# A change to a kernel

A Trainium2 kernel in Tile. Each change is traced through the code before it is run; then its result is given, and at the end why.

## The inputs

From the reference program:

~~~python
D_MODEL = 1024
BATCH = 1
SEQ = 1024
DEPTH = 1
HEAD_DIM = 64
MIX_WIDTH = D_MODEL
N_FOX_HEADS = MIX_WIDTH // (2 * HEAD_DIM)
N_SWA_HEADS = MIX_WIDTH // (2 * HEAD_DIM)
N_SWA_KV_HEADS = 2
SWA_GROUP = N_SWA_HEADS // N_SWA_KV_HEADS
WINDOW = 128
Q_BLOCK = 128
ROPE_THETA = 10000.0
N_MEM = 256
N_XATTN_HEADS = 4
XATTN_HEAD_DIM = D_MODEL // N_XATTN_HEADS
N_GROUPS = 4
EXPERTS_PER_GROUP = 8
N_EXPERTS = N_GROUPS * EXPERTS_PER_GROUP
TOP_K_IN_GROUP = 2
D_EXPERT = 512
ROW_BLOCK = 128
LN_EPS = 1e-5
FOX_W = N_FOX_HEADS * HEAD_DIM
SWA_Q_W = N_SWA_HEADS * HEAD_DIM
SWA_KV_W = N_SWA_KV_HEADS * HEAD_DIM
IN_SIZES = (FOX_W, FOX_W, FOX_W, N_FOX_HEADS, SWA_Q_W, SWA_KV_W, SWA_KV_W)
IN_PROJ_W = sum(IN_SIZES)
kernel_name = 'hybrid_fox_swa_sink_hmoe_deepnorm'
~~~

The reference program's inputs, by name, type and shape:

~~~text
x: float32 [1, 1024, 1024]
mem: float32 [1, 256, 1024]
positions: int32 [1, 1024]
w_in: float32 [1, 1024, 2312]
b_forget: float32 [1, 8]
sinks: float32 [1, 8]
w_mix_out: float32 [1, 1024, 1024]
ln_mix_g: float32 [1, 1024]
ln_mix_b: float32 [1, 1024]
w_xq: float32 [1, 1024, 1024]
w_xkv: float32 [1, 1024, 2048]
w_xout: float32 [1, 1024, 1024]
ln_x_g: float32 [1, 1024]
ln_x_b: float32 [1, 1024]
w_route_group: float32 [1, 1024, 4]
b_route_group: float32 [1, 4]
w_route_expert: float32 [1, 4, 1024, 8]
b_route_expert: float32 [1, 4, 8]
w_exp_gate: float32 [1, 32, 1024, 512]
w_exp_up: float32 [1, 32, 1024, 512]
w_exp_down: float32 [1, 32, 512, 1024]
ln_ffn_g: float32 [1, 1024]
ln_ffn_b: float32 [1, 1024]
~~~

## The kernel

This version passes the check below. Parts that the changes do not touch are left out, as marked.

~~~python
import math
from contextlib import ExitStack
import numpy as np
import concourse.bass as bass
import concourse.tile as tile
from concourse import mybir
from concourse._compat import with_exitstack
F32 = mybir.dt.float32
F32R = mybir.dt.float32r
BF16 = mybir.dt.bfloat16
I32 = mybir.dt.int32
U32 = mybir.dt.uint32
AF = mybir.ActivationFunctionType
OP = mybir.AluOpType
AX = mybir.AxisListType
P = 128
T = 1024
NT = T // P
D = 1024
ND = D // P
NEXP = 32
DE = 512
NEG = -1.0e30
ALPHA = 2.0 ** 0.25
EPS = 1e-5
GSC = 2.0 / ALPHA
SLOTS_A = 19
SLOTS = 27
CAPE = 1024
# ... lines 30 to 41 left out
def layer(ctx, tc, xT, x, memT, pos, wqk, wv, wf, wsq, wskv, b_forget, sinks, w_out, g1, b1,
          wxkv, wxqT, wxo, g2, b2, gb2, wr, br, wgu, wd, g3, b3, invf, out, dbg=None):
    nc = tc.nc
    consts = ctx.enter_context(tc.tile_pool(name="consts", bufs=1))
    sm = ctx.enter_context(tc.tile_pool(name="small", bufs=2))
    dr = ctx.enter_context(tc.tile_pool(name="dr", bufs=1, space=bass.MemoryType.DRAM))
    pools = ExitStack()
    ps = pools.enter_context(tc.tile_pool(name="ps", bufs=1, space=bass.MemoryType.PSUM))
    psS = pools.enter_context(tc.tile_pool(name="psS", bufs=1, space=bass.MemoryType.PSUM))
    blk = ExitStack()
    s4p = ctx.enter_context(tc.tile_pool(name="s4", bufs=SLOTS))
    r0p = ctx.enter_context(tc.tile_pool(name="r0p", bufs=NR))
# ... lines 54 to 59 left out
    def s4(name, shape=(P, 1024), dt=F32):
        if name in LOWS:
            nlow[name] = nlow.get(name, 0) + 1
            if nlow[name] <= NR:
                return r0p.tile(list(shape), dt, tag="r0", name=name)
        if name in LONG:
            return s4a.tile(list(shape), dt, tag="s4a", name=name)
        return s4p.tile(list(shape), dt, tag="s4", name=name)
    def pw1(name, shape=(P, 512), dt=F32):
        return ps.tile(list(shape), dt, tag="w", name=name, bufs=4)
    def pS(name, shape=(P, 1024)):
        return psS.tile(list(shape), F32, tag="S", name=name, bufs=2)
# ... lines 72 to 80 left out
    class Stream:
        def __init__(self, name, srcs, shape, ahead=2):
            self.name, self.srcs, self.shape, self.ahead = name, srcs, list(shape), ahead
            self.raw, self.hl = {}, {}
            self.nl = self.ns = 0
        def load(self, n):
            while self.nl < min(n, len(self.srcs)):
                r = s4(self.name + "r", self.shape)
# ... lines 89 to 91 left out
        def split(self, n):
            self.load(n)
            while self.ns < min(n, len(self.srcs)):
                hi, lo = s4(self.name + "h", self.shape, F32R), s4(self.name + "l", self.shape, F32R)
# ... lines 96 to 98 left out
        def get(self, i, pre=1):
            self.split(i + 1)
            self.load(i + 1 + self.ahead)
# ... lines 102 to 111 left out
    def drain(g):
        for _ in g:
            pass
    def bcast(name, src, pool=None, n=D, q=None):
        v_ = s4(name, (P, n)) if pool is None else pool.tile([P, n], F32, name=name)
        (q or nc.gpsimd).dma_start(v_, bass.AP(tensor=src.tensor, offset=src.offset, ap=[[0, P], [1, n]]))
        return v_
    oT_d = dr.tile([NT, P, ND, P], F32, name="oT_d")
    h1_d = dr.tile([T, D], F32, name="h1_d")
    h2_d = dr.tile([T, D], F32, name="h2_d")
    c_d = dr.tile([8, T], F32, name="c_d")
    y_d = dr.tile([2 * T, D], F32, name="y_d")
    xr, kvr = [], []
    wf_sb = consts.tile([P, ND, 32], F32, name="wf_sb")
    nc.vector.memset(wf_sb, 0.0)
    for k in range(ND):
# ... lines 128 to 132 left out
        if k == 0:
            for a in range(2):
                nc.sync.dma_start(r[:, 512 * a:512 * a + 512], xT[0][:, 512 * a:512 * a + 512])
                ks = slice(a, 1 + 3 * a)
# ... lines 137 to 142 left out
    bf_sb = bcast("bf_sb", b_forget, consts, 8)
    jp = s4("jp", (P, P), I32)
    nc.gpsimd.iota(jp, pattern=[[1, P]], base=0, channel_multiplier=-1)
    identF = consts.tile([P, P], F32, name="identF")
    nc.vector.tensor_scalar(identF, jp, 0.0, None, op0=OP.is_equal)
    identR = consts.tile([P, P], F32R, name="identR")
    nc.vector.tensor_copy(identR, identF)
    identB = consts.tile([P, P], BF16, name="identB")
    nc.vector.tensor_copy(identB, identF)
    low = consts.tile([P, P], BF16, name="low")
    nc.vector.tensor_scalar(low, jp, 0.0, None, op0=OP.is_gt)
    onesB = consts.tile([P, P], BF16, name="onesB")
    nc.vector.memset(onesB, 1.0)
    upto = consts.tile([P, P], F32, name="upto")
    nc.vector.tensor_scalar(upto, jp, 0.0, None, op0=OP.is_ge)
    onesF = consts.tile([P, P], F32, name="onesF")
    nc.vector.memset(onesF, 1.0)
    causal = consts.tile([P, P], BF16, name="causal")
    nc.vector.tensor_scalar(causal, jp, 0.0, -NEG, op0=OP.is_gt, op1=OP.mult)
    sel = consts.tile([P, 8], F32, name="sel")
# ... lines 163 to 174 left out
    ME = [Stream("mem", [memT[a] for a in range(2)], (P, 4, 256))
          for _ in range(2)]
# ... lines 177 to 179 left out
    pi = consts.tile([P, NT], I32, name="pi")
    nc.gpsimd.dma_start(pi, pos)
    iv = consts.tile([P, 32], F32, name="iv")
    nc.gpsimd.dma_start(iv, bass.AP(tensor=invf.tensor, offset=invf.offset, ap=[[0, P], [1, 32]]))
    sinkB = consts.tile([P, 8], F32, name="sinkB")
    nc.gpsimd.dma_start(sinkB, bass.AP(tensor=sinks.tensor, offset=sinks.offset, ap=[[0, P], [1, 8]]))
    nsink = consts.tile([P, 8], F32, name="nsink")
    pf_ = consts.tile([P, NT], F32, name="pf_")
    def rotary():
# ... lines 189 to 198 left out
        nc.vector.tensor_scalar(kk, ang, 1.0 / (2 * math.pi), magic, op0=OP.mult, op1=OP.add)
        nc.vector.tensor_scalar(kk, kk, magic, None, op0=OP.subtract)
        nc.vector.scalar_tensor_tensor(rr, kk, -c1, ang, op0=OP.mult, op1=OP.add)
        nc.vector.scalar_tensor_tensor(rr, kk, -c2_, rr, op0=OP.mult, op1=OP.add)
        nc.vector.scalar_tensor_tensor(rr, kk, -c3, rr, op0=OP.mult, op1=OP.add)
# ... lines 204 to 209 left out
        nc.vector.tensor_scalar(cosT, kk, -2.0, 1.0, op0=OP.mult, op1=OP.add)
# ... lines 211 to 219 left out
    KV = [pS("pkv", (P, 4, 256)) for _ in range(2)]
    pf = [pw1("pf") for _ in range(2)]
    xh, xl, wk_h, wk_l = [], [], [], []
    for k in range(ND):
# ... lines 224 to 230 left out
        if k == 0:
            for a in range(2):
                c, ks = slice(512 * a, 512 * a + 512), slice(a, 1 + 3 * a)
# ... lines 234 to 239 left out
        for t in range(NT):
            ts = slice(t * P, t * P + P)
# ... lines 242 to 250 left out
        if k >= 4:
            SQ.load(k - 3)
# ... lines 253 to 256 left out
    WV.load(2)
    KH = [s4("KH", dt=F32R) for _ in range(2)]
    KL = [s4("KL", dt=F32R) for _ in range(2)]
    Vs = s4("Vs", (P, NT, P))
    def rope_(o, z, n, t):
# ... lines 262 to 264 left out
        cb = cosT[:, t, None, :].to_broadcast([P, 2 * n, 32])
        sb = sinT[:, t, None, :].to_broadcast([P, n, 32])
        nc.vector.tensor_mul(o.rearrange("p (h d) -> p h d", d=32), z.rearrange("p (h d) -> p h d", d=32), cb)
# ... lines 268 to 271 left out
    def k_rope(b):
        src = KV[b]
        tl = slice(4 * b, 4 * b + 4)
# ... lines 275 to 277 left out
        cb, sb = [m[:, tl, None, :].to_broadcast([P, 4, 2, 32]) for m in (cosT, sinT)]
        for a in range(2):
            za = src[:, :, 0:128].rearrange("p t (h a d) -> p t h a d", a=2, d=32)[:, :, :, a]
            nc.vector.tensor_mul(kt[:, :, :, a], za, cb)
# ... lines 282 to 284 left out
        nk = [s4("nk", (P, 4, 2, 2, 64), F32R) for _ in range(2)]
# ... lines 286 to 291 left out
    def k_flip(b, nk):
        ts = slice(4 * b * P, (4 * b + 4) * P)
# ... lines 294 to 305 left out
    def q_proj(t):
        pz = pw1("pz")
        ts = slice(t * P, t * P + P)
# ... lines 309 to 332 left out
    def v_proj(half, t):
# ... lines 334 to 336 left out
        ts = slice(t * P, t * P + P)
# ... lines 338 to 342 left out
    def swa_main():
        st = {}
        def score(t, g):
            if g == 0:
                q_flip(t)
            keys = slice(max(t - 1, 0) * P, max(t - 1, 0) * P + 256)
# ... lines 349 to 355 left out
        def soft1(t, g):
            S = st[t, g]
            m_ = sm.tile([P, 4], F32, name="m_")
            for j in range(4):
                nc.vector.tensor_tensor_reduce(S[:, j], S[:, j], maskW if t else mask0, scale=1.0, scalar=-3.0e38,
                                               op0=OP.add, op1=OP.max, accum_out=m_[:, j:j + 1])
            nc.vector.scalar_tensor_tensor(m_, m_, -1.0, nsink[:, 4 * g:4 * g + 4], op0=OP.mult, op1=OP.min)
            es = sm.tile([P, 4], F32, name="es")
            nc.vector.tensor_sub(es, m_, nsink[:, 4 * g:4 * g + 4])
            nc.scalar.activation(es, es, AF.Exp)
            l_ = sm.tile([P, 4], F32, name="l_")
# ... lines 367 to 389 left out
        def value(t):
# ... lines 391 to 396 left out
            o_ = sm.tile([P, 4, P], F32, name="osw", tag="o2k")
            nc.scalar.activation(o_.rearrange("p a b -> p (a b)"), av, AF.Copy)
            nc.gpsimd.dma_start(oT_d[t][:, 4:8, :], o_)
# ... lines 400 to 423 left out
    def fill1():
# ... lines 425 to 429 left out
        QK.load(2)
# ... lines 431 to 437 left out
    def forget(g):
# ... lines 439 to 444 left out
        z, e_, u, ln, d_, lf, pre = [fg[:, a] for a in range(7)]
# ... lines 446 to 448 left out
        nc.vector.tensor_scalar(u, e_, 1.0, None, op0=OP.add)
        nc.scalar.activation(ln, u, AF.Ln)
        nc.vector.tensor_scalar(d_, u, -1.0, None, op0=OP.add)
# ... lines 452 to 454 left out
        nc.vector.tensor_sub(ln, ln, d_)
        nc.vector.scalar_tensor_tensor(lf, z, 0.0, ln, op0=OP.min, op1=OP.subtract)
# ... lines 457 to 459 left out
        fox_c.extend((lf, pre))
    fox_c = []
    def run_sums():
# ... lines 463 to 466 left out
        cs1 = sm.tile([P, 8 * NT], F32, name="cs1")
# ... lines 468 to 470 left out
        cs2 = sm.tile([8 * NT, P], F32, name="cs2")
        nc.vector.tensor_copy(cs2, pt)
        nc.gpsimd.dma_start(c_d.rearrange("h (t p) -> (h t) p", p=P), cs2)
    def fox_proj(p, res):
        QS = []
        hi, lo = QK.get(2 * p)
        for n in range(2):
            pq = pw1("pq")
            c = slice(n * 512, n * 512 + 512)
# ... lines 480 to 483 left out
            for h in range(2):
                r0, o0 = 64 * h, 64 * (1 - h)
                nc.scalar.activation(qs[r0:r0 + 64, h], pq[r0:r0 + 64], AF.Copy, scale=-0.125)
                nc.vector.scalar_tensor_tensor(qs[o0:o0 + 64, h], pq[r0:r0 + 64], -0.125,
                                               f(qs[r0:r0 + 64, h]), op0=OP.mult, op1=OP.subtract)
            QS.append(qs)
        KS = [s4("KS", (P, T), F32R) for _ in range(2)]
        K2 = s4("K2", (P, T), F32R)
        hi, lo = QK.get(2 * p + 1)
        for n in range(2):
            pq = pw1("pk2")
            c = slice(n * 512, n * 512 + 512)
# ... lines 496 to 498 left out
            for h in range(2):
                r0, o0 = 64 * h, 64 * (1 - h)
                nc.scalar.activation(KS[h][r0:r0 + 64, c], pq[r0:r0 + 64], AF.Copy)
                nc.scalar.activation(KS[h][o0:o0 + 64, c], pq[r0:r0 + 64], AF.Copy)
                nc.vector.tensor_sub(K2[r0:r0 + 64, c], pq[r0:r0 + 64], f(KS[h][r0:r0 + 64, c]))
        CB = [bcast("cB", c_d[2 * p + h, :]) for h in range(2)]
        res.append((QS, KS, K2, CB))
    def fox_main(p, QS, KS, K2, CB, scale):
        st, PT = {}, {}
        def score(i, h):
            n = (i + 1) * P
            qc = slice((i % 4) * P, (i % 4) * P + P)
            r0 = 64 * h
            S = pS("S")
            q = QS[i // 4]
            for c0 in range(0, n, 512):
                w = max(min(512, n - c0), 256)
                cs = slice(c0, c0 + w)
                last = c0 + 512 >= n
                mm(S[:, cs], q[:, h, qc], KS[h][:, cs], start=True, stop=False, skip_group_check=True)
                mm(S[:, cs], q[r0:r0 + 64, h, qc], K2[r0:r0 + 64, cs], start=False, stop=not last,
                   skip_group_check=True)
                if last:
                    mm(S[:, i * P:n], identB, causal, start=False, stop=True, skip_group_check=True)
            m_ = sm.tile([P, 1], F32, name="fm")
            nc.vector.tensor_tensor_reduce(S[:, 0:n], S[:, 0:n], CB[h][:, 0:n], scale=1.0, scalar=3.0e38,
                                           op0=OP.add, op1=OP.min, accum_out=m_)
            p_ = s4("Pf")
            l_ = sm.tile([P, 1], F32, name="fl")
# ... lines 528 to 534 left out
        def flip(i, h):
            p_, _ = st.pop((i, h))
# ... lines 537 to 550 left out
        def value(i2):
# ... lines 552 to 562 left out
            o_ = sm.tile([P, 2, P], F32, name="ofx", tag="o2k")
            nc.scalar.activation(o_.rearrange("p a b -> p (a b)"), av, AF.Copy)
            nc.gpsimd.dma_start(oT_d[2 * i2:2 * i2 + 2, :, p, :].rearrange("t p c -> p t c"), o_)
# ... lines 566 to 600 left out
    for p in range(4):
        if p < 3:
            fl = fox_proj(p + 1, res)
        else:
            ME[0].load(2)
            WK.load(2)
# ... lines 607 to 610 left out
    nhalf = consts.tile([P, 1], F32, name="nhalf")
    nc.vector.memset(nhalf, -0.5)
    def norm1(y, res_, o):
        nc.vector.scalar_tensor_tensor(o, res_, ALPHA, y, op0=OP.mult, op1=OP.add)
        st6 = sm.tile([P, 2, 6], F32, name="st6")
        for a in range(2):
            nc.vector.bn_stats(st6[:, a], o[:, a * 512:a * 512 + 512])
        mv = sm.tile([P, 2], F32, name="mv")
        nc.vector.bn_aggr(mv, st6)
        rs = sm.tile([P, 1], F32, name="rs")
        nc.gpsimd.tensor_scalar(rs, mv[:, 1:2], EPS, None, op0=OP.add)
        nc.gpsimd.tensor_tensor(rs, rs, nhalf, op=OP.pow)
        return mv, rs
    def norm2(t_, mv, rs, g, b, o):
        nc.vector.scalar_tensor_tensor(t_, t_, mv[:, 0:1], g, op0=OP.subtract, op1=OP.mult)
        nc.vector.scalar_tensor_tensor(o, t_, rs, b, op0=OP.mult, op1=OP.add)
# ... lines 627 to 660 left out
    def out_main():
# ... lines 662 to 665 left out
        for t in range(NT):
            oh, ol = o_hl.pop(t)
            py = pS("py")
            for k in range(ND):
                wh, wl = wo[k]
                for n in range(2):
                    c = slice(n * 512, n * 512 + 512)
# ... lines 673 to 682 left out
            mv, rs = norm1(py, raw_x.pop(t), h1)
            norm2(h1, mv, rs, g1v, b1v, h1)
# ... lines 685 to 687 left out
    XQ.load(2)
    drain(out_main())
    Ah, Al = {}, {}
    def a_main():
        for h in range(4):
# ... lines 693 to 695 left out
            for f2 in range(4):
                pa = pw1("pa", (P, 2, 256))
                for ff in range(2):
                    fs_ = slice((2 * f2 + ff) * P, (2 * f2 + ff + 1) * P)
# ... lines 700 to 705 left out
                hs = slice(256 * (h % 2), 256 * (h % 2) + 256)
# ... lines 707 to 709 left out
    for _ in range(7):
# ... lines 711 to 726 left out
    for t in range(NT):
        for r in (2 * t, 2 * t + 1):
            nc.gpsimd.dma_start(y_d[r * P:r * P + P, :], zero)
# ... lines 730 to 733 left out
        for k in range(ND):
            for n in range(2):
                c = slice(n * 512, n * 512 + 512)
                mm3(S2[:, c], a_[:, k], b_[:, k], Ah[k // 2, n][:, k % 2], Al[k // 2, n][:, k % 2], k == 0, k == ND - 1)
        m_ = sm.tile([P, 4], F32, name="xm")
        nc.vector.tensor_reduce(m_, S, axis=AX.X, op=OP.max)
        nc.vector.tensor_scalar(m_, m_, -0.0625, None, op0=OP.mult)
        p_ = s4("Px", (P, 4, 256))
        l_ = sm.tile([P, 4], F32, name="xl_")
# ... lines 743 to 749 left out
        if t == NT - 3:
            ME[1].load(2)
        if t == NT - 2:
            WVm.load(2)
# ... lines 754 to 756 left out
    def b_main():
        m_ = [ME[1].get(0), ME[1].get(1)]
        for h in range(4):
            vh, vl = s4("vh", (P, 2, 256), F32R), s4("vl", (P, 2, 256), F32R)
            for c in range(2):
                hi, lo = WVm.get(2 * h + c)
                if c == 0:
                    XO.load(2 * h + 2)
# ... lines 765 to 773 left out
            for mb in range(2):
                ms = slice(mb * P, mb * P + P)
                for n in range(2):
                    cs = slice(n * 512, n * 512 + 512)
# ... lines 778 to 791 left out
    gb_sb = consts.tile([P, 2, ND], F32, name="gb_sb")
    nc.gpsimd.dma_start(gb_sb, gb2)
    br40 = consts.tile([P, 40], F32, name="br40")
    nc.vector.memset(br40[:, 4:8], 2.0 * NEG)
    for a, c, n in ((0, 0, 4), (4, 8, 32)):
        nc.gpsimd.dma_start(br40[:, c:c + n], bass.AP(tensor=br.tensor, offset=br.offset + a, ap=[[0, P], [1, n]]))
    wg = consts.tile([P, ND, 80], F32, name="wg")
# ... lines 799 to 806 left out
    csn = consts.tile([P, 40], F32, name="csn")
    nc.vector.tensor_scalar(csn, pgb[:, 0:40], -1.0, None, op0=OP.mult)
    nc.vector.tensor_add(br40, br40, pgb[:, 40:80])
    i36 = consts.tile([P, 36], I32, name="i36")
    nc.gpsimd.iota(i36, pattern=[[1, 36]], base=0, channel_multiplier=0)
    base = consts.tile([P, 36], F32, name="base")
    nc.vector.tensor_scalar(base[:, 0:4], i36[:, 0:4], 1024.0, None, op0=OP.mult)
    nc.vector.tensor_scalar(base[:, 4:36], i36[:, 4:36], -4.0, 1024.0, op0=OP.add, op1=OP.mult)
    tok = consts.tile([P, NT], I32, name="tok")
    nc.gpsimd.iota(tok, pattern=[[P, NT]], base=0, channel_multiplier=1)
    M36 = consts.tile([P, NT, 36], BF16, name="M36")
    Mc = consts.tile([P, NT + 1, 36], BF16, name="Mc")
    nc.vector.memset(Mc[:, 0], 0.0)
    prow = consts.tile([P, NT, 8], I32, name="prow")
    nc.vector.memset(prow, 0)
    far = s4("far", (P, 512), I32)
    nc.vector.memset(far, FAR)
    asg = consts.tile([P, NT, 2, 2], I32, name="asg")
    for c in range(2):
        nc.gpsimd.iota(asg[:, :, c, 0], pattern=[[2 * P, NT]], base=c, channel_multiplier=2)
# ... lines 827 to 835 stand in the diff
    io1 = consts.tile([P, P], BF16, name="io1")
    nc.vector.tensor_copy(io1, io_i)
    tokc = consts.tile([P, NT, 2], BF16, name="tokc")
    nc.gpsimd.iota(io_i[:, 0:NT], pattern=[[0, NT]], base=0, channel_multiplier=1)
    nc.vector.tensor_copy(tokc[:, :, 0], io_i[:, 0:NT])
    nc.gpsimd.iota(io_i[:, 0:NT], pattern=[[1, NT]], base=0, channel_multiplier=0)
    nc.vector.tensor_copy(tokc[:, :, 1], io_i[:, 0:NT])
    acc2 = consts.tile([P, 2, 2], F32, name="acc2")
    nc.vector.memset(acc2, 0.0)
    xg2 = []
    def first_rows():
        ig = consts.tile([P, 2], I32, name="ig")
        nc.vector.scalar_tensor_tensor(ig, acc2[:, :, 1], float(P), acc2[:, :, 0], op0=OP.mult, op1=OP.add)
        for c in range(2):
            x_ = s4("xg")
            i_ = nc.gpsimd.indirect_dma_start(
                out=x_, out_offset=None, in_=h2_d,
# ... lines 853 to 858 stand in the diff
    def route_a(t, pl):
        lg = lgt[:, t % 2]
        mv, rs = stats.pop(t)
        nc.vector.scalar_tensor_tensor(lg, csn, mv[:, 0:1], pl, op0=OP.mult, op1=OP.add)
        nc.vector.scalar_tensor_tensor(lg, lg, rs, br40, op0=OP.mult, op1=OP.add)
        m8 = sm.tile([P, 2, 8], F32, name="m8")
        i8 = sm.tile([P, 2, 8], U32, name="i8")
        q_ = sm.tile([P, 8], F32, name="rq")
        nc.vector.max(m8[:, 0], lg[:, 0:8])
        nc.vector.max_index(i8[:, 0], m8[:, 0], lg[:, 0:8])
        goh = sm.tile([P, 4], F32, name="goh")
        nc.vector.tensor_tensor(goh, io32[:, 0:4], i8[:, 0, 0:1].to_broadcast([P, 4]), op=OP.not_equal)
        el = sm.tile([P, 32], F32, name="el")
        nc.vector.scalar_tensor_tensor(el.rearrange("p (g e) -> p g e", e=8),
                                       goh[:, :, None].to_broadcast([P, 4, 8]), NEG,
                                       lg[:, 8:40].rearrange("p (g e) -> p g e", e=8),
# ... lines 875 to 885 stand in the diff
        _, _, m8, q_ = rts[t][:4]
        nmg, sg, dx, ex = q_[:, 0:1], q_[:, 1:2], q_[:, 2:3], q_[:, 4:8]
        lg = lgt[:, t % 2]
        nc.vector.tensor_add(Mc[:, t + 1], Mc[:, t], M36[:, t])
        nc.vector.tensor_scalar(nmg, m8[:, 0, 0:1], -1.0, None, op0=OP.mult)
        nc.scalar.activation(ex, lg[:, 0:4], AF.Exp, bias=nmg, accum_out=sg)
        nc.vector.tensor_sub(dx, m8[:, 1, 1:2], m8[:, 1, 0:1])
        nc.scalar.activation(dx, dx, AF.Exp)
        nc.vector.scalar_tensor_tensor(sg, dx, 1.0, sg, op0=OP.add, op1=OP.mult)
        nc.vector.tensor_scalar(sg, sg, 1.0 / GSC, None, op0=OP.mult)
# ... lines 896 to 898 left out
    def route_b(t, first=False):
        pr = pav("pr", (P, 36))
        mm(pr, low, M36[:, t], start=True, stop=False)
        mm(pr, onesB, Mc[:, t], start=False, stop=True)
        vs = sm.tile([P, 2], F32, name="vs")
        nc.vector.scalar_tensor_tensor(vs, pr[:, 4:6], 1.0, M36[:, t, 4:6], op0=OP.add, op1=OP.mult)
        oh = sm.tile([P, 2, P], BF16, name="oh")
        nc.vector.tensor_tensor(oh, io1[:, None, :].to_broadcast([P, 2, P]),
                                vs[:, :, None].to_broadcast([P, 2, P]), op=OP.is_equal)
        rk = sm.tile([P, 36], F32, name="rk")
        rts[t] += (rk, oh)
        if first:
# ... lines 911 to 913 left out
        nc.vector.tensor_add(rk, pr, base)
# ... lines 915 to 920 left out
    def route_c(t):
        if t < NT - 1:
            rows2(t)
        goh, oh12, _, _, rk, _ = rts.pop(t)
        nc.vector.tensor_mul(oh12, oh12, rk[:, None, 4:36].to_broadcast([P, 2, 32]))
        with nc.allow_low_precision(reason="a whole number below 2^24 and zeros"):
            nc.vector.tensor_reduce(prow[:, t, 1:3], oh12, axis=AX.X, op=OP.add)
        new = []
        for c in (1, 2):
            new.append(nc.gpsimd.indirect_dma_start(
# ... lines 931 to 944 stand in the diff
            out=grec_d, out_offset=bass.IndirectOffsetOnAxis(ap=gp[:, 0:1], axis=0),
            in_=prow[:, t, :], in_offset=None))
        for i_ in new:
            for j_ in scat:
                tc.declare_no_dep(i_.ins, j_.ins, reason="distinct slots")
            scat.append(i_)
    order = list(range(4))
    for g in range(3):
# ... lines 953 to 959 stand in the diff
            for k in ks:
                w_ = alloc("wgu" if k < ND else "wd")
                i_ = (q or nc.sync).dma_start(w_, wgu[e, k * P:k * P + P].rearrange("p a c -> p (a c)") if k < ND
                                       else wd[e, (k - ND) * P:(k - ND + 1) * P])
                if (e, k) == (order[PRE[-1] // 12], PRE[-1] % 12):
                    tc.add_manual_dep(i_.ins, xg2[1][1], mybir.DependencyInfo(
                        mybir.DependencyClass.Sync, mybir.DependencyReason.DATA), reason="order")
                WG[e, k] = w_
    todo = [(s, k) for s in range(NEXP) for k in range(12)]
    def r0_(name):
        return r0p.tile([P, 1024], F32, tag="r0", name=name)
    def ld_ws(n):
        while NEXP * 12 - len(todo) < n and todo:
            s, k = todo.pop(0)
            i = 12 * s + k - RX
            if 0 <= i < 3 * (NR + SLOTS) and i % (NR + SLOTS) < NR:
                ld_w(order[s], [k], alloc=r0_)
            else:
                ld_w(order[s], [k])
# ... lines 979 to 998 left out
    HALF = [slice(0, 512), slice(512, 1024)]
    nst = {}
    def norm_pre(t, py, a):
        c = HALF[a]
        if a == 0:
            nst[t] = s4("h2"), sm.tile([P, 2, 6], F32, name="st6")
        h2, st6 = nst[t]
        nc.vector.scalar_tensor_tensor(h2[:, c], hrs[t][:, c], ALPHA, py[a], op0=OP.mult, op1=OP.add)
        nc.vector.bn_stats(st6[:, a], h2[:, c])
    def norm_stats(t):
        hrs.pop(t)
        mv = sm.tile([P, 2], F32, name="mv")
        nc.vector.bn_aggr(mv, nst[t][1])
        rs = sm.tile([P, 1], F32, name="rs")
        nc.gpsimd.tensor_scalar(rs, mv[:, 1:2], EPS, None, op0=OP.add)
        nc.gpsimd.tensor_tensor(rs, rs, nhalf, op=OP.pow)
        stats[t] = mv, rs
    def norm_post(t):
        h2 = nst.pop(t)[0]
        mv, rs = stats[t]
        for c in HALF:
            nc.vector.scalar_tensor_tensor(h2[:, c], h2[:, c], mv[:, 0:1], g2v[:, c], op0=OP.subtract, op1=OP.mult)
        for c in HALF:
            nc.vector.scalar_tensor_tensor(h2[:, c], h2[:, c], rs, b2v[:, c], op0=OP.mult, op1=OP.add)
        (nc.gpsimd if t < NT - 1 else nc.scalar).dma_start(h2_d[t * P:t * P + P, :], h2)
    tail = ctx.enter_context(ExitStack())
    tail.enter_context(tc.manual_schedule(engines={mybir.EngineType.PE}))
    ld_h1(0)
    for t in range(NT):
        th, tl = pTx.pop(t)
        py = [pS("py2")[:, 0:512] for _ in range(2)]
        ld_h1(t + 1)
        for n in range(2):
            c = HALF[n]
            for k in range(8):
                mm3(py[n], th[:, k], tl[:, k], Bh[k // 2, n][:, k % 2], Bl[k // 2, n][:, k % 2], k == 0, k == 7)
                if (n, k) == (0, 1) and t > 0:
                    u_flip(t - 1, 1)
                    norm_post(t - 1)
                if (n, k) == (0, 3) and t > 0:
                    route_a(t - 1, logits(t - 1))
                    gates_(t - 1)
                if (n, k) == (1, 0):
                    norm_pre(t, py, 0)
                if (n, k) == (1, 1) and t > 0:
                    route_b(t - 1)
                if (n, k) == (1, 3):
                    u_flip(t, 0)
                if (n, k) == (1, 4) and t > 0:
                    route_c(t - 1)
                if (n, k) == (1, 5) and t + 1 < NT:
                    x_flip(t + 1)
        norm_pre(t, py, 1)
        norm_stats(t)
        ld_ws(PRE[t])
    tail.close()
    tail.enter_context(tc.manual_schedule(engines={mybir.EngineType.PE, mybir.EngineType.DVE}))
    u_flip(NT - 1, 1)
    norm_post(NT - 1)
# ... lines 1058 to 1064 left out
    route_b(NT - 1, first=True)
# ... lines 1066 to 1068 left out
    cnt = consts.tile([P, 36], I32, name="cnt")
    nc.vector.tensor_copy(cnt, pc)
    cls = consts.tile([1, NEXP + 1], I32, name="cls")
    nc.vector.tensor_scalar(cls[:, 0:NEXP], cnt[0:1, 4:36], 1, 0, op0=OP.subtract, op1=OP.max)
    nc.vector.tensor_scalar(cls[:, 0:NEXP], cls[:, 0:NEXP], 2 * P - 1, None, op0=OP.min)
    nc.vector.tensor_scalar(cls[:, 0:NEXP], cls[:, 0:NEXP], 5, None, op0=OP.arith_shift_right)
    ov = sm.tile([1, 2], F32, name="ov")
    nc.vector.tensor_reduce(ov[:, 0:1], pc[0:1, 4:36], axis=AX.X, op=OP.max)
    nc.vector.tensor_reduce(ov[:, 1:2], pc[0:1, 0:3], axis=AX.X, op=OP.max)
    nc.vector.scalar_tensor_tensor(cls[:, NEXP:NEXP + 1], ov[:, 0:1], 2.0, ov[:, 1:2], op0=OP.mult, op1=OP.max)
# ... lines 1079 to 1081 left out
    m4p = ctx.enter_context(tc.tile_pool(name="m4", bufs=1, reuse_waits="tile"))
    psm = ctx.enter_context(tc.tile_pool(name="psm", bufs=1, space=bass.MemoryType.PSUM, reuse_waits="tile"))
    def pm(name, shape, bufs):
        return psm.tile(list(shape), F32, tag=name, name=name, bufs=bufs)
    def m4(name, tag, bufs, shape=(P, 1024), dt=F32):
        return m4p.tile(list(shape), dt, tag=tag, name=name, bufs=bufs)
    kinds = {k_: n for n, k_ in enumerate(
        [("t", r0) for r0 in (0, 64, 96, 128, 160, 192)] + [("y", 0), ("y", P)])}
    gkinds = {k_: n for n, k_ in enumerate((a, r0) for a in "AB" for r0 in (0, 64, P, P + 64))}
    ri = m4("ri", "xo", 1, (NEXP, 2, 2 * P, 2), I32)
    nc.gpsimd.dma_start(ri[:, 0].rearrange("p c o -> p (c o)"),
                        rec_d.rearrange("(e c) o -> e (c o)", e=NEXP)[:, 0:4 * P])
    rd = ri[:, 1].rearrange("p (o c) d -> p o (c d)", o=2)
    rt_ = m4("rt_", "xoT", 1, (NEXP, 2, 8, NEXP), I32)
# ... lines 1096 to 1098 left out
    idx = consts.tile([P, len(kinds), NEXP], I32, name="idx")
    gts = consts.tile([P, 8, NEXP], I32, name="gts")
    ra, rg = rt_[:, 0], rt_[:, 1]
    for q in range(4):
        rows = slice(32 * q, 32 * q + 32)
        for k0, k1, b0 in ((0, 1, 0), (1, 6, 2)) if q == 0 else ((0, 1, 1), (5, 6, 7)) if q == 1 else ():
            nc.vector.tensor_scalar(idx[rows, k0:k1], ra[:, b0:b0 + k1 - k0], 1, None, op0=OP.arith_shift_right)
        nc.vector.tensor_copy(idx[rows, 6:8], ra[:, q:8:4])
        nc.vector.tensor_copy(gts[rows, 0:4], rg[:, q % 2:8:2])
        nc.vector.tensor_copy(gts[rows, 4:8], rg[:, 0:8:2])
    def ix(key, e):
        return idx[:, kinds[key], e:e + 1]
    def gx(key, e):
        return gts[:, gkinds[key], e:e + 1].bitcast(F32)
    ET = mybir.EngineType
    def free(i_, keys):
        for k_ in keys:
            tc.declare_no_dep(i_.ins, group=k_, reason="distinct rows")
    def gather(dst, src, ix_, lim):
        return nc.gpsimd.indirect_dma_start(
            out=dst, out_offset=None, in_=src, in_offset=bass.IndirectOffsetOnAxis(ap=ix_, axis=0),
            bounds_check=lim, oob_is_err=False)
    def xp(xg, xt_, r0, n, part):
        rows = slice(r0, r0 + n)
        pt = pm("w", (P, 4, n), 4)
        for j in range(4):
            c = 4 * part + j
            nc.tensor.transpose(pt[:, j], xg[rows, c * P:c * P + P], identF[rows, rows])
        dst = xt_[:, 4 * part:4 * part + 4, rows]
# ... lines 1128 to 1131 left out
    class Unit:
        def __init__(self, R, e, gate, xrow, r0, y):
            self.R, self.e, self.gate, self.xrow, self.r0, self.y = R, e, gate, xrow, r0, y
        def up(self, xt_, r0, k):
            R, e = self.R, self.e
            n = P // R
# ... lines 1138 to 1141 left out
            for h in range(n):
                mm(self.pg[R * h:R * h + R], xt_[:, k, r0:r0 + R], w_[:, :, h * w:h * w + w],
                   start=k == 0, stop=k == ND - 1, skip_group_check=True)
            if k == ND - 1:
                a_ = m4("a_", "a_", 2, (P, w))
# ... lines 1147 to 1149 left out
        def flip(self):
            nb = 2 if self.R == 64 else 1
# ... lines 1152 to 1154 left out
            self.aT = m4("aT", "aT", 2, (P, nb, P))
            nc.scalar.activation(self.aT, pt, AF.Copy)
        def down(self):
            R, e = self.R, self.e
            n = P // R
            w = D // n
            self.py = py = pm("pyd", (P, w), 2)
            for c in range(4):
                lt = self.aT[:, c % 2, 64 * (c // 2):64 * (c // 2) + 64] if R == 64 else \
                    self.aT[:, 0, 32 * c:32 * c + 32]
                for h in range(n):
                    mm(py[R * h:R * h + R], lt, WG[e, ND + c][:, h * w:h * w + w],
                       start=c == 0, stop=c == 3, skip_group_check=True)
        def store(self):
            R, e = self.R, self.e
            n = P // R
            w = D // n
            to = slice(self.r0, self.r0 + R)
            for h in range(n):
                rows, c = slice(R * h, R * h + R), slice(h * w, h * w + w)
                nc.vector.scalar_tensor_tensor(self.y[to, c], self.py[rows], self.gate[rows], self.xrow[to, c],
                                               op0=OP.mult, op1=OP.add)
    def scatter(e, y, dst):
        i_ = nc.gpsimd.indirect_dma_start(
            out=y_d, out_offset=bass.IndirectOffsetOnAxis(ap=dst, axis=0),
            in_=y, in_offset=None, bounds_check=2 * T - 1, oob_is_err=False)
        free(i_, [f"y{g}" for g in range(4)] + [f"c{g}" for g in range(4) if g != e // 8])
# ... lines 1182 to 1217 stand in the diff
    CE = [ET.DVE, ET.Pool, ET.Activation]
    def comb_rest(g, j0, n_g):
        for j in range(j0, 9):
            if j < 8:
                when(n_g > j * P if j > j0 else None, comb_load, g, j)
            if j > j0:
                when(n_g > (j - 1) * P if j - 1 > j0 else None, comb_ab, g, j - 1)
    def when(cond, fn, *a):
        if cond is None:
            fn(*a)
        else:
            with tc.If(cond):
                fn(*a)
    def block(e, n_e, j):
        iw = sm.tile([P, 4, 2], I32, name="iw")
        r0 = e * CAPE + j * P
        nc.gpsimd.dma_start(iw[:, 0], rec_d[r0:r0 + P, :])
        for u in range(2):
            for h in range(2):
                nc.gpsimd.dma_start(iw[64 * h:64 * h + 64, 2 + u],
                                    rec_d[r0 + 64 * u:r0 + 64 * u + 64, :])
        nc.vector.tensor_scalar(iw[:, 1, 0:1], iw[:, 0, 0:1], 1, None, op0=OP.arith_shift_right)
        xo = m4("xo", "xo", 1)
        gather(xo, h2_d, iw[:, 1, 0:1], T - 1)
        xo_ = m4("xoT", "xoT", 1, (P, ND, P))
        for part in range(2):
            xp(xo, xo_, 0, P, part)
        y_ = m4("y_", "y_", 2)
        for u in range(2):
            with tc.If(n_e > j * P + 64 * u):
                un = Unit(64, e, iw[:, 2 + u, 1:2].bitcast(F32), xo, 64 * u, y_)
                for k in range(ND):
                    un.up(xo_, 64 * u, k)
                un.flip()
                un.down()
                un.store()
                scatter(e, y_[64 * u:64 * u + 64], iw[0:64, 2 + u, 0:1])
    def overflow():
        for e in range(NEXP):
# ... lines 1257 to 1267 stand in the diff
                    comb_a(g, j)
                    comb_b(g, j, True)
    xgs, xts, ns = {}, {}, {}
    def ld_g(s):
        if s < NEXP:
            e = order[s]
            ns[s] = nc.values_load(cnt[0:1, 4 + e:5 + e], engines=[POOL], min_val=0, max_val=T)
            if s < 2:
                xgs[s] = xg2[s][0]
                return
            xgs[s] = m4("xg", "xg", 3)
            gather(xgs[s][0:64], h2_d, idx[0:64, kinds["t", 0], e:e + 1], T - 1)
            with tc.If(ns[s] > 64):
                gather(xgs[s][64:96], h2_d, ix(("t", 64), e)[0:32], T - 1)
                with tc.If(ns[s] > 96):
                    gather(xgs[s][96:128], h2_d, ix(("t", 96), e)[0:32], T - 1)
    def nxt(s, part):
        if s < NEXP:
            xp(xgs[s], xts[s], 0, 64, part)
    def units(s, c):
        e = order[s]
        n = c // 2 + 1
        Rs = [64] * (n - 1) + [64 if c % 2 else 32]
        ks = [("A" if R == 64 else "B", 64 * i) for i, R in enumerate(Rs)]
        ys = [m4("y_", "y_", 2) for _ in range(0, n, 2)]
        us = [Unit(R, e, gx(k_, e), xgs[s] if i < 2 else xos[s], 64 * (i % 2), ys[i // 2])
              for i, (R, k_) in enumerate(zip(Rs, ks))]
# ... lines 1295 to 1306 stand in the diff
                down(us[0])
                us[1].flip()
                for part in range(2):
                    xp(xos[s], xo_, 0, sum(Rs[2:]), part)
            for j in range(ND + 4 * len(ws) - 4):
                for i, u in enumerate(ws):
                    k = j - 4 * i
                    if 0 <= k < ND:
                        u.up(*src[b + i], k)
                        if u is us[-1] and n > 1 and k in (3, 5):
                            nxt(s + 1, k // 4)
                if j < 2 and n > 1 and b == 0:
                    xp(xgs[s], xts[s], 64, Rs[1], j)
                if j == 2 and b and n == 4:
                    down(us[1])
                if j == 9:
                    ws[0].flip()
        if n > 1:
            down(us[-2])
        else:
            nxt(s + 1, 0)
            nxt(s + 1, 1)
# ... lines 1329 to 1340 stand in the diff
                with tc.If(ns[s] > P + 64):
                    gather(xos[s][64:128], h2_d, ix(("t", P + 64), e)[0:64], T - 1)
        cl = nc.values_load(cls[0:1, e:e + 1], engines=EW, min_val=0, max_val=7)
        for c in tc.Switch({q: cl for q in EW}, 8):
            units(s, c)
    first, last, ng = {}, {}, {}
    def at(d, s, *job):
        d.setdefault(s, []).append(job)
    for g in range(3):
        s0 = order.index(8 * g + 7) + 1
# ... lines 1351 to 1356 stand in the diff
                ng[g] = nc.values_load(cnt[0:1, g:g + 1], engines=CE, min_val=0, max_val=T)
            fn = {"load": comb_load, "ab": comb_ab}[kind]
            when(ng[g] > j * P, fn, g, j)
    ctx.enter_context(tc.manual_schedule())
    ld_g(0)
# ... lines 1362 to 1369 stand in the diff
    ld_ws(36)
    for s in range(NEXP):
        ld_g(s + 2)
# ... lines 1373 to 1387 stand in the diff
_INVF = (10000.0 ** (-np.arange(32, dtype=np.float64) / 32)).astype(np.float32)
def layout(i):
    a = lambda v: np.ascontiguousarray(np.asarray(v))
    w_in = a(i["w_in"])[0]
    x = a(i["x"])[0]
    wqk = np.stack([w_in[:, o + p * 128:o + p * 128 + 128].reshape(8, 128, 128).transpose(1, 0, 2)
                    for p in range(4) for o in (0, 512)])
    wf = w_in[:, 1536:1544].reshape(8, 128, 8).transpose(1, 0, 2)
    kvq = a(i["w_xkv"])[0].reshape(8, 128, 16, 128).transpose(2, 1, 0, 3)
    wo = a(i["w_mix_out"])[0]
    rows = [wo[:512]]
    for j in range(4):
        for g in range(2):
            r = 512 + (g * 4 + j) * 64
            rows.append(wo[r:r + 64])
    wo = np.concatenate(rows).reshape(8, 128, 1024)
    wre = a(i["w_route_expert"])[0]
    wr = np.concatenate([a(i["w_route_group"])[0], wre.transpose(1, 0, 2).reshape(1024, 32)], axis=1)
    br = np.concatenate([a(i["b_route_group"])[0], a(i["b_route_expert"])[0].reshape(32)])
    wgu = np.stack([a(i["w_exp_gate"])[0], a(i["w_exp_up"])[0]], axis=2)
    return {
        "xT": x.T.reshape(8, 128, 1024), "x": x, "memT": a(i["mem"])[0].T.reshape(2, 4, 128, 256).transpose(0, 2, 1, 3),
        "pos": a(i["positions"])[0].reshape(8, 128).T, "wqk": wqk,
# ... lines 1411 to 1414 left out
        "wxqT": a(i["w_xq"])[0].T.reshape(8, 128, 1024), "wxo": a(i["w_xout"])[0].reshape(8, 128, 1024),
# ... lines 1416 to 1421 left out
def kernel(**inputs):
# ... lines 1423 to 1428 left out
    for name, v in layout(inputs).items():
        v = np.ascontiguousarray(v)
        arrays[f"in_{name}_dram"] = v
        args.append(nc.dram_tensor(f"in_{name}_dram", v.shape, _mybir.dt.from_np(v.dtype), kind="ExternalInput").ap())
# ... lines 1433 to 1437 left out
~~~

## The check

Each version is built for the chip and then run in the instruction-level simulator with its race detector on. The run must end, and the outputs must be finite and agree with the reference within bounds. A version can fail by a data race, a semaphore race, a deadlock, NaN or inf, wrong values, a read of memory that it has not written, or a refusal by the build. The simulator fills memory that was never written with NaN and refuses most reads of bytes that still belong to an earlier tile. Tile gives a tile its slot at its first write; tiles of one tag take their slots in the order in which the code first writes them, while other ready work may be reordered; a deadlock over slots is found when the kernel is built.

## Change 1, to the kernel above

~~~diff
--- before.py
+++ after.py
@@ -827,9 +827,9 @@
     nc.vector.tensor_copy(prow[:, :, 5:7], asg[:, :, :, 0])
     nc.vector.tensor_copy(prow[:, :, 0], tok)
     rec_d = dr.tile([NEXP * CAPE, 2], I32, name="rec_d")
-    grec_d = dr.tile([4 * T, 8], I32, name="grec_d")
+    grec_d = dr.tile([8 * T, 8], I32, name="grec_d")
     nc.gpsimd.dma_start(rec_d.rearrange("(p c) o -> p (c o)", p=P), far)
-    nc.gpsimd.dma_start(grec_d.rearrange("(p c) o -> p (c o)", p=P), far[:, 0:256])
+    nc.gpsimd.dma_start(grec_d.rearrange("(p c) o -> p (c o)", p=P), far)
     scat = []
     io_i = consts.tile([P, P], I32, name="io_i")
     nc.gpsimd.iota(io_i, pattern=[[1, P]], base=1, channel_multiplier=0)
@@ -853,6 +853,9 @@
                 in_offset=bass.IndirectOffsetOnAxis(ap=ig[:, c:c + 1], axis=0))
             xg2.append((x_, i_.ins.name))
     lgt = consts.tile([P, 2, 40], F32, name="lgt")
+    oh2 = [consts.tile([P, 2, 36], F32, name="oh2") for _ in range(2)]
+    for o_ in oh2:
+        nc.vector.memset(o_, 0.0)
     io32 = consts.tile([P, 32], F32, name="io32")
     nc.vector.tensor_copy(io32, i36[:, 0:32])
     rts = {}
@@ -875,11 +878,12 @@
                                        op0=OP.mult, op1=OP.add)
         nc.vector.max(m8[:, 1], el)
         nc.vector.max_index(i8[:, 1], m8[:, 1], el)
-        oh12 = sm.tile([P, 2, 32], F32, name="oh12")
+        oh12 = oh2[t % 2][:, :, 0:32]
         nc.vector.tensor_tensor(oh12, io32[:, None, :].to_broadcast([P, 2, 32]),
                                 i8[:, 1, 0:2, None].to_broadcast([P, 2, 32]), op=OP.is_equal)
         nc.vector.tensor_scalar(goh, goh, -1.0, 1.0, op0=OP.mult, op1=OP.add)
         nc.vector.tensor_add(M36[:, t, 4:36], oh12[:, 0], oh12[:, 1])
+        nc.vector.tensor_sub(goh[:, 3:4], goh[:, 3:4], M36[:, t, 35:36])
         nc.vector.tensor_copy(M36[:, t, 0:4], goh)
         rts[t] = (goh, oh12, m8, q_)
     def gates_(t):
@@ -931,14 +935,15 @@
                 out=rec_d, out_offset=bass.IndirectOffsetOnAxis(ap=prow[:, t, c:c + 1], axis=0),
                 in_=asg[:, t, c - 1], in_offset=None))
         gp = sm.tile([P, 3], I32, name="gp")
-        nc.vector.tensor_mul(goh, goh, rk[:, 0:4])
+        o_ = oh2[t % 2]
+        nc.vector.tensor_mul(o_[:, 0, 32:36], goh, rk[:, 0:4])
         with nc.allow_low_precision(reason="a whole number below 2^24 and zeros"):
-            nc.vector.tensor_reduce(gp[:, 0:1], goh, axis=AX.X, op=OP.add)
+            nc.vector.tensor_reduce(gp[:, 0:1], o_[:, :, 31:36], axis=AX.XY, op=OP.add)
         nc.vector.tensor_scalar(gp[:, 1:2], gp[:, 0:1], P - 1, 3,
                                 op0=OP.bitwise_and, op1=OP.logical_shift_left)
         nc.vector.tensor_scalar(gp[:, 2:3], gp[:, 0:1], 7, 7,
                                 op0=OP.logical_shift_right, op1=OP.bitwise_and)
-        nc.vector.tensor_scalar(gp[:, 0:1], gp[:, 0:1], 3 * T, None, op0=OP.bitwise_and)
+        nc.vector.tensor_scalar(gp[:, 0:1], gp[:, 0:1], 7 * T, None, op0=OP.bitwise_and)
         nc.vector.tensor_tensor(gp[:, 0:1], gp[:, 0:1], gp[:, 1:2], op=OP.bitwise_or)
         nc.vector.tensor_tensor(gp[:, 0:1], gp[:, 0:1], gp[:, 2:3], op=OP.bitwise_or)
         new.append(nc.gpsimd.indirect_dma_start(
@@ -953,7 +958,7 @@
         for k in range(4):
             order += [8 * g + 4 + k, 8 * g + 8 + k]
     order = order[:20] + [20, 21, 24, 22, 23] + list(range(25, 32))
-    assert sorted(order) == list(range(NEXP))
+    assert sorted(order) == list(range(NEXP)) and order[-1] == NEXP - 1
     WG = {}
     def ld_w(e, ks, q=None, alloc=s4):
         if e < NEXP:
@@ -1182,36 +1187,52 @@
         tc.add_to_no_dep_group(f"y{e // 8}", i_.ins)
     PEN, ACT_, DVE_, POOL = ET.PE, ET.Activation, ET.DVE, ET.Pool
     EW = [PEN, ACT_, DVE_, POOL]
-    gra = m4("gra", "gra", 1, (P, 4, 8, 8), I32)
+    gra = m4("gra", "gra", 1, (P, 5, 8, 8), I32)
     cb = {}
+    def gra_load(a, b, to, q):
+        q.dma_start(gra[:, to:to + b - a].rearrange("p g j c -> p g (j c)"),
+                    grec_d.rearrange("(g p j) c -> p g (j c)", p=P, j=8)[:, a:b])
+    fi = consts.tile([P, 2, 2], I32, name="fi")
+    for b in range(2):
+        own = ix(("y", P * b), NEXP - 1)
+        nc.vector.tensor_scalar(fi[:, b, 0:1], own, 1, None, op0=OP.arith_shift_right)
+        nc.vector.tensor_scalar(fi[:, b, 1:2], own, 1, None, op0=OP.bitwise_xor)
+    def y_gather(r_, ix_, g):
+        i_ = gather(r_, y_d, ix_, 2 * T - 1)
+        free(i_, [f"y{a}" for a in range(4) if a != g])
+        tc.add_to_no_dep_group(f"c{g}", i_.ins)
     def comb_load(g, j):
         cb[g, j] = r0, r1 = [r0_(n) for n in ("r0", "r1")]
         gr = gra[:, g, j]
         for r_, c in ((r0, 5), (r1, 6)):
-            i_ = gather(r_, y_d, gr[:, c:c + 1], 2 * T - 1)
-            free(i_, [f"y{a}" for a in range(4) if a != g])
-            tc.add_to_no_dep_group(f"c{g}", i_.ins)
+            y_gather(r_, gr[:, c:c + 1], min(g, 3))
+    def ln(t_):
+        n = t_.shape[0]
+        st6 = sm.tile([P, 2, 6], F32, name="st6")
+        for a in range(2):
+            nc.vector.bn_stats(st6[0:n, a], t_[:, a * 512:a * 512 + 512])
+        mv = sm.tile([P, 2], F32, name="mv")
+        nc.vector.bn_aggr(mv[0:n], st6[0:n])
+        return mv[0:n]
+    def ln_out(t_, mv, o_, ix_, again=False):
+        n = t_.shape[0]
+        rs = sm.tile([P, 1], F32, name="rs")[0:n]
+        nc.gpsimd.tensor_scalar(rs, mv[:, 1:2], EPS * GSC * GSC, None, op0=OP.add)
+        nc.gpsimd.tensor_tensor(rs, rs, nhalf[0:n], op=OP.pow)
+        norm2(t_, mv, rs, g3v[0:n], b3v[0:n], o_)
+        i_ = nc.gpsimd.indirect_dma_start(
+            out=out, out_offset=bass.IndirectOffsetOnAxis(ap=ix_, axis=0),
+            in_=o_, in_offset=None, bounds_check=T - 1, oob_is_err=False)
+        if not again:
+            free(i_, ["out"])
+            tc.add_to_no_dep_group("out", i_.ins)
     def comb_a(g, j):
         r0, r1 = cb[g, j]
         nc.vector.tensor_add(r0, r0, r1)
-        st6 = sm.tile([P, 2, 6], F32, name="st6")
-        for a in range(2):
-            nc.vector.bn_stats(st6[:, a], r0[:, a * 512:a * 512 + 512])
-        mv = sm.tile([P, 2], F32, name="mv")
-        nc.vector.bn_aggr(mv, st6)
-        cb[g, j] = r0, r1, mv
+        cb[g, j] = r0, r1, ln(r0)
     def comb_b(g, j, again=False):
         r0, r1, mv = cb.pop((g, j))
-        rs = sm.tile([P, 1], F32, name="rs")
-        nc.gpsimd.tensor_scalar(rs, mv[:, 1:2], EPS * GSC * GSC, None, op0=OP.add)
-        nc.gpsimd.tensor_tensor(rs, rs, nhalf, op=OP.pow)
-        norm2(r0, mv, rs, g3v, b3v, r1)
-        i_ = nc.gpsimd.indirect_dma_start(
-            out=out, out_offset=bass.IndirectOffsetOnAxis(ap=gra[:, g, j, 0:1], axis=0),
-            in_=r1, in_offset=None, bounds_check=T - 1, oob_is_err=False)
-        if not again:
-            free(i_, ["out"])
-            tc.add_to_no_dep_group("out", i_.ins)
+        ln_out(r0, mv, r1, gra[:, g, j, 0:1], again)
     def comb_ab(g, j):
         comb_a(g, j)
         comb_b(g, j)
@@ -1257,11 +1278,13 @@
             n_e = nc.values_load(cnt[0:1, 4 + e:5 + e], engines=EW, min_val=0, max_val=T)
             with tc.If(n_e > 2 * P):
                 ld_w(e, range(12), nc.gpsimd)
-                for j in range(2, T // P):
+                for j in range(0 if e == NEXP - 1 else 2, T // P):
                     with tc.If(n_e > j * P):
                         block(e, n_e, j)
-        for g in range(4):
-            n_g = nc.values_load(cnt[0:1, g:g + 1], engines=CE, min_val=0, max_val=T)
+        gra_load(7, 8, 4, nc.gpsimd)
+        for g in range(5):
+            c = 35 if g == 4 else g
+            n_g = nc.values_load(cnt[0:1, c:c + 1], engines=CE, min_val=0, max_val=T)
             for j in range(8):
                 with tc.If(n_g > j * P):
                     comb_load(g, j)
@@ -1295,12 +1318,20 @@
         xo_ = m4("xoT", "xoT", 1, (P, ND, P)) if n > 2 else None
         src = [(xts[s], 0), (xts[s], 64), (xo_, 0), (xo_, 64)]
         def down(u):
+            i = us.index(u)
+            b, rows = i // 2, slice(0, 64 * (i % 2) + u.R)
+            if s == NEXP - 1:
+                to = slice(u.r0, u.r0 + u.R)
+                nc.vector.tensor_add(fr[b][to], fr[b][to], u.xrow[to])
+                u.xrow = fr[b]
             u.down()
             u.store()
-            i = us.index(u)
             if i % 2 or i == n - 1:
-                rows = 64 * (i % 2) + u.R
-                scatter(e, ys[i // 2][0:rows], ix(("y", P * (i // 2)), e)[0:rows])
+                if s == NEXP - 1:
+                    y_ = ys[b][rows]
+                    ln_out(y_, ln(y_), fr[b][rows], fi[rows, b, 0:1])
+                else:
+                    scatter(e, ys[b][rows], ix(("y", P * b), e)[rows])
         for b in range(0, n, 2):
             ws = us[b:b + 2]
             if b:
@@ -1329,12 +1360,18 @@
         us[-1].flip()
         down(us[-1])
     xos = {}
+    fr = []
     def step(s):
         e = order[s]
         if s + 1 < NEXP:
             xts[s + 1] = m4("xgT", "xgT", 2, (P, ND, P))
         xos[s] = m4("xo", "xo", 1)
+        if s == NEXP - 1:
+            fr.extend(r0_("fr") for _ in range(2))
+            y_gather(fr[0], fi[:, 0, 1:2], 3)
         with tc.If(ns[s] > P):
+            if s == NEXP - 1:
+                y_gather(fr[1], fi[:, 1, 1:2], 3)
             gather(xos[s][0:32], h2_d, ix(("t", P), e)[0:32], T - 1)
             with tc.If(ns[s] > P + 32):
                 gather(xos[s][32:64], h2_d, ix(("t", P + 32), e)[0:32], T - 1)
@@ -1351,6 +1388,9 @@
         for j, d in enumerate((1, 3, 5, 7) if g < 2 else (1, 2, 3, 4)):
             at(first, s0 + d, "load", g, j)
             at(last, s0 + d + (2 if g < 2 else 1), "ab", g, j)
+    for j in range(2):
+        at(first, NEXP - 1, "load", 3, j)
+        at(last, NEXP - 1 + j, "ab", 3, j)
     def jobs(d, s):
         for kind, g, j in d.get(s, ()):
             if g not in ng:
@@ -1362,8 +1402,7 @@
     ld_g(1)
     ld_ws(WX)
     g3v, b3v = bcast("g3v", g3, m4p, q=nc.sync), bcast("b3v", b3, m4p, q=nc.sync)
-    nc.sync.dma_start(gra.rearrange("p g j c -> p g (j c)"),
-                      grec_d.rearrange("(g p j) c -> p g (j c)", p=P, j=8))
+    gra_load(0, 4, 0, nc.sync)
     xts[0] = m4("xgT", "xgT", 2, (P, ND, P))
     nxt(0, 0)
     nxt(0, 1)
@@ -1373,15 +1412,11 @@
         jobs(first, s)
         step(s)
         ld_ws(12 * (s + 4))
-        if s == NEXP - 1:
-            g = 3
-            n_g = nc.values_load(cnt[0:1, g:g + 1], engines=CE, min_val=0, max_val=T)
-            for j in range(2):
-                when(n_g > j * P, comb_load, g, j)
         jobs(last, s)
-    for j in range(2):
-        when(n_g > j * P, comb_ab, g, j)
-    when(n_g > 2 * P, comb_rest, g, 2, n_g)
+    for s in range(NEXP, NEXP + 4):
+        jobs(first, s)
+        jobs(last, s)
+    when(ng[3] > 2 * P, comb_rest, 3, 2, ng[3])
     ov = nc.values_load(cls[0:1, NEXP:NEXP + 1], engines=EW, min_val=0, max_val=2 * T)
     with tc.If(ov > 4 * P):
         overflow()
~~~

### Trace

1. Hunks in order.
 - `grec_d` grows from 4T to 8T rows and is filled from all of `far`.
 - `oh2`: two new F32 tiles [P, 2, 36] from `consts`, each memset to 0.
 - `route_a`: `oh12` becomes a view of `oh2[t % 2]`; expert 31's column is subtracted from `goh[:, 3:4]`.
 - `route_c`: the group product goes to columns 32:36 of `oh2`, the reduction runs over 31:36 in XY, and the mask becomes 7T.
 - The assert gains `order[-1] == NEXP - 1`.
 - `gra` gets a fifth slab; `gra_load`, `fi`, `y_gather`, `ln` and `ln_out` are new; comb is refactored onto them.
 - `overflow` treats expert 31 from block 0 and adds a fifth group.
 - `units`/`step`: expert 31 normalises and writes `out` itself, using `fr` tiles of tag "r0".
 - Group 3's combination becomes jobs; `gra` is loaded by `gra_load(0, 4, 0, nc.sync)`.

2. `grec_d` sizes. 8 * 1024 rows of 8 int32 give 65536 words. The rearrange gives 128 partitions of 64 rows, hence 512 words each, and `far` is (P, 512). The shapes agree.

3. Position arithmetic, by hand. `base` for column 35 is (35 - 4) * 1024 = 31744. A token of expert 31 with rank 5 has `goh` zero in all four columns, because column 3 is 1 - 1. The slice 31:36 then holds 31749 in one row of column 31, zeros in the other row, and zeros in 32:36. The sum is 31749; `& 7168` gives 7168, the low part 5 << 3 = 40, the high part (31749 >> 7) & 7 = 0. The slot is 7208, inside 8192. A group-1 token of rank 200 gives 1224: 1024 + 72 * 8 + 1 = 1601, unchanged from before. The arithmetic holds provided row 1 of columns 32:36 stays zero; only the memset writes it.

4. Does the in-place view hurt `prow`? `tensor_mul(oh12, oh12, rk...)` writes columns 0:32, `tensor_reduce(prow[:, t, 1:3], oh12...)` reads the same columns, and the new write touches 32:36 of row 0 only. No conflict there.

5. Where do the two `oh2` tiles live? The line is `oh2 = [consts.tile([P, 2, 36], F32, name="oh2") for _ in range(2)]`, and the pool is `tc.tile_pool(name="consts", bufs=1)`. No `tag` is passed and no `bufs` override is given. A tag defaults to the tile's name, and tiles of one tag share `bufs` slots. Is the default really the `name`? `bcast` writes `v_ = ... pool.tile([P, n], F32, name=name)`; `g3v` and `b3v` come through it from `m4p` with bufs=1 and are both live through every `norm2` of `ln_out`. If the Python variable `v_` decided, those two would share one slot, so the given name separates them. In the other direction, `sm.tile(..., name="st6")` is called again and again and rotates over two slots under its name. In `pw1`, `pS` and `m4` several live tiles of one name come with an explicit count: `pw1` has `bufs=4`, `pS` has `bufs=2`, `m4` takes a `bufs`. So both `oh2` tiles have tag "oh2", and that tag has one slot.

6. Lifetimes of those tiles. The loop `for o_ in oh2: nc.vector.memset(o_, 0.0)` first-writes tile 0, then tile 1. Tile 0 takes the slot. Tile 1 gets a slot at its memset, which must await the release of tile 0, and the release depends on all accessors of tile 0. These are `route_a` and `route_c` for t = 0, 2, 4 and 6.

7. Could tile 0 finish early if other work is moved ahead of the memset? Even t is followed through.
 - t = 0: `route_a(0)` and `route_c(0)` use tile 0 only.
 - t = 1: `oh12 = oh2[1]...`; the `is_equal` write comes after tile 1's memset, and `M36[:, 1, 4:36]` is computed from it.
 - t = 2: `route_c(2)` needs `rk`, made from `pr`, made by `mm(pr, onesB, Mc[:, 2])`. `Mc[:, 2]` is written by `tensor_add(Mc[:, t + 1], Mc[:, t], M36[:, t])` at t = 1, so it needs `M36[:, 1]`.
 - t = 6, the last user of tile 0, needs `Mc[:, 6]`, hence `M36[:, 5]`, `M36[:, 3]` and `M36[:, 1]`.
 Thus memset of tile 1 waits for the release of tile 0; that waits for `route_c(6)`; that waits for `M36[:, 1]`; that waits for the memset of tile 1. The cycle is a data cycle, so no reordering dissolves it. The PE order held by `manual_schedule` around the loop only tightens it.

8. Remaining places. `fi` reads `ix(("y", P * b), NEXP - 1)`; all 128 partitions of `idx[:, 6:8]` are written by the four `q` passes. The shift and xor on int32 are Vector bit operations, which the Trainium skill's page on DVE scalar operands and raw-bit mode describes as passing raw bits exactly. With destination 2 * token + c, `>> 1` gives the token and `^ 1` its other row.

9. Does `fr` see group 3's earlier rows? `y_gather(fr[0], fi[:, 0, 1:2], 3)` frees only "y0" to "y2", so the scatters of experts 24 to 30 stay ordered before it. Expert 31 is last, as the assert checks. A token has two distinct experts, so the partner row belongs to another expert. Rows whose index is out of bounds are skipped by the gather; FAR's definition is in lines left out.

10. `fr` and jobs. At s = 31, jobs(first) takes four "r0" tiles for (3, 0) and (3, 1), then `fr` takes two; NR stands in omitted lines, so capacity cannot be formed. `at(last, 32, ...)` is served by the loop to NEXP + 4. `tensor_add(fr[b][to], fr[b][to], u.xrow[to])` has both SBUF inputs at the same start partition, so the two-quadrant hazard of the Vector engine does not arise.

11. Overflow. Expert 31 is redone from block 0 into `y_d`, and `gra_load(7, 8, 4, nc.gpsimd)` with count column 35 gives those tokens a combination. The indices agree.

12. Weighing. The routing arithmetic and the direct path for expert 31 hold on the printed lines. The two `oh2` tiles under one name in a one-slot pool form a slot cycle on every schedule, and it should be met when the kernel is built, before any value is computed. The residual doubt is whether a repeated name could earn its own slot; steps 5 to 7 point against it. The forecast is a deadlock over slots.

Verdict before the run: it deadlocks (chance of passing: 6 in 100).

### Result

The version deadlocked.

~~~text
DeadlockException: Deadlock detected!
Tile oh2_6646 (needed by I-6648, InstMemset from kernel.py::858) is waiting for a slot of tag 'oh2' (without tag= or offset=, a tile's tag is its name) of pool 'consts' (bufs=1); all of that tag's slots are held by oh2_6645.
Tile wgu_7912 (needed by I-7913, InstDMACopy from kernel.py::967) is waiting for a slot of tag 'r0' of pool 'r0p' (bufs=7); all of that tag's slots are held by B0_6192, B0_6193, B0_6312, B0_6313, B0_6432, B0_6433, B0_6540.
If the tiles on a line above must be live at the same time, raise bufs= for their tag or give some of them another tag.
  line 1469, in kernel: with _tile.TileContext(nc) as tc:
~~~

## Trying a fix

Step 5 finds the one-slot tag and steps 6 and 7 the cycle: `oh2_6646`, needed by the `InstMemset` at line 858, waits for the slot that `oh2_6645` holds in `consts` (bufs=1). The line on `wgu_7912` and `B0_6192` likely follows from the stopped routing. A repair can give tag 'oh2' two slots or give one of the two tiles another tag.

~~~diff
--- before.py
+++ after.py
@@ -854,5 +854,5 @@
             xg2.append((x_, i_.ins.name))
     lgt = consts.tile([P, 2, 40], F32, name="lgt")
-    oh2 = [consts.tile([P, 2, 36], F32, name="oh2") for _ in range(2)]
+    oh2 = [consts.tile([P, 2, 36], F32, name="oh2", bufs=2) for _ in range(2)]
     for o_ in oh2:
         nc.vector.memset(o_, 0.0)
~~~

With two slots both memsets proceed and both tiles stay live to the last `route_c`, so the data cycle is gone. The new slot costs 288 bytes per partition, and `gra` has already grown by 256; the space total is not printed. The message gives tag 'r0' seven slots; group 3's four tiles plus two `fr` need six. What remains is a fault in expert 31's direct path, whose routing arithmetic and write order hold on the printed lines. Chance of passing: 77 in 100.

The patched version passed the check.

The run confirms that two slots for tag 'oh2' suffice and that the build and the check then pass; the patched version was not run on a chip. The patch cures the fault and keeps the whole change at the price of one more slot. It leaves another place to mend: in `overflow`, expert 31 is redone only under `tc.If(n_e > 2 * P)`, but its tokens are combined whenever `overflow` runs.

## Why change 1 failed

The message states the deciding rule: without `tag=` or `offset=` a tile's tag is its name. Two such tiles of one name in one pool that are live together therefore need two slots. Before the change `oh12` came from `sm`, opened with `bufs=2`, as a fresh tile for each t. No `oh12` tile was written ahead of the loop and kept through it, so each slot could be released before its next use.

On a chip. The build stops while the instructions are being ordered, so no program exists and nothing reaches a chip.

The trace in hindsight. Steps 5 to 7 decided it. The message confirms the tag rule, which step 5 had inferred from `g3v` and `b3v`, and so settles the doubt left in step 12.

Step 11 is too broad. Expert 31 is redone only under `tc.If(n_e > 2 * P)`, while the fifth group is combined whenever `overflow` runs. If another expert or a group sets it off and expert 31 has no more than 256 tokens, those tokens are combined from rows of `y_d` that expert 31 did not write. The patched version keeps those lines, and they have no part in the deadlock. Step 8 cites its page for the shift and the xor alike: the operations that the page lists as exact in raw-bit mode are AND, OR, XOR and the logical shifts, and the line shifts with `arith_shift_right`.

Step 10 left the 'r0' capacity open; the message shows bufs=7, against the six tiles it counted. Whether weight tiles leave that room rests on omitted lines; the patched version, which keeps those six, passed. The bound on FAR in step 9 also rests on left-out lines.

To carry over. When a change creates several tiles under one fixed name without a tag of their own, count the slots of that name's tag, which are the pool's `bufs` unless the call gives its own, against the tiles live together. Where the slots are fewer, follow whether the last use of a tile that holds a slot depends on the first write of the tile that waits for it.
